# A change to a kernel

A Trainium2 kernel in Tile. Each change is traced through the code before it is run; then its result is given, and at the end why.

## The inputs

From the reference program:

~~~python
D_MODEL = 1024
BATCH = 1
SEQ = 1024
DEPTH = 1
CHUNK = 64
W_LRU = D_MODEL
LRU_HEADS = 16
LRU_HEAD_DIM = W_LRU // LRU_HEADS
CONV_WIDTH = 4
LRU_C = 8.0
W_POOL = D_MODEL
POOL_WINDOWS = (2, 4, 8, 16)
POOL_GROUPS = len(POOL_WINDOWS)
POOL_GROUP_DIM = W_POOL // POOL_GROUPS
LN_EPS = 1e-5
DEEPNORM_ALPHA = (2.0 * DEPTH) ** 0.25
DEEPNORM_BETA = (8.0 * DEPTH) ** -0.25
IN_WIDTH = 2 * W_LRU + 2 * W_POOL + 2 * D_MODEL
kernel_name = "hybrid_rglru_multiscale_pool_gated"
_drawn_inputs = setup_inputs
def setup_inputs(seed: int = 0) -> dict:
    key = jax.random.key(seed)
    ks = jax.random.split(key, 20)
    f32 = jnp.float32
    x = jax.random.normal(ks[0], (BATCH, SEQ, D_MODEL), f32)
    w_in = jax.random.normal(ks[1], (DEPTH, D_MODEL, IN_WIDTH), f32) * D_MODEL ** -0.5
    b_in = 0.01 * jax.random.normal(ks[2], (DEPTH, IN_WIDTH), f32)
    conv_w = jax.random.normal(ks[3], (DEPTH, CONV_WIDTH, W_LRU), f32) * CONV_WIDTH ** -0.5
    conv_b = 0.01 * jax.random.normal(ks[4], (DEPTH, W_LRU), f32)
    w_rgate = jax.random.normal(ks[5], (DEPTH, LRU_HEADS, LRU_HEAD_DIM, LRU_HEAD_DIM), f32) * LRU_HEAD_DIM ** -0.5
    b_rgate = 0.01 * jax.random.normal(ks[6], (DEPTH, W_LRU), f32)
    w_igate = jax.random.normal(ks[7], (DEPTH, LRU_HEADS, LRU_HEAD_DIM, LRU_HEAD_DIM), f32) * LRU_HEAD_DIM ** -0.5
    b_igate = 0.01 * jax.random.normal(ks[8], (DEPTH, W_LRU), f32)
    a_c = jax.random.uniform(ks[9], (DEPTH, W_LRU), f32, 0.9, 0.999)
    sig = a_c ** (1.0 / LRU_C)
    lru_lambda = jnp.log(sig) - jnp.log1p(-sig)
    w_pool = jax.random.normal(ks[10], (DEPTH, POOL_GROUPS, POOL_GROUP_DIM, POOL_GROUP_DIM), f32) * POOL_GROUP_DIM ** -0.5
    b_pool = 0.01 * jax.random.normal(ks[11], (DEPTH, W_POOL), f32)
    pool_scale = 1.0 + 0.1 * jax.random.normal(ks[12], (DEPTH, W_POOL), f32)
    w_proj_a = jax.random.normal(ks[13], (DEPTH, W_LRU, D_MODEL), f32) * (W_LRU ** -0.5 * DEEPNORM_BETA)
    w_proj_b = jax.random.normal(ks[14], (DEPTH, W_POOL, D_MODEL), f32) * (W_POOL ** -0.5 * DEEPNORM_BETA)
    w_out = jax.random.normal(ks[15], (DEPTH, D_MODEL, D_MODEL), f32) * (D_MODEL ** -0.5 * DEEPNORM_BETA)
    b_out = 0.01 * jax.random.normal(ks[16], (DEPTH, D_MODEL), f32)
    ln_gain = 1.0 + 0.02 * jax.random.normal(ks[17], (DEPTH, D_MODEL), f32)
    ln_bias = 0.02 * jax.random.normal(ks[18], (DEPTH, D_MODEL), f32)
    return {"x": x, "w_in": w_in, "b_in": b_in, "conv_w": conv_w, "conv_b": conv_b,
            "w_rgate": w_rgate, "b_rgate": b_rgate, "w_igate": w_igate, "b_igate": b_igate,
            "lru_lambda": lru_lambda, "w_pool": w_pool, "b_pool": b_pool, "pool_scale": pool_scale,
            "w_proj_a": w_proj_a, "w_proj_b": w_proj_b, "w_out": w_out, "b_out": b_out,
            "ln_gain": ln_gain, "ln_bias": ln_bias}
def setup_inputs(seed=0):
    import zlib
    import numpy as np
    out = dict(_drawn_inputs(seed))
    spreads = {}
    factors = {'b_in': 8.0,
     'conv_b': 8.0,
     'w_rgate': 2.686,
     'b_rgate': 200.0,
     'b_igate': 200.0,
     'b_pool': 8.0,
     'pool_scale': 6.966,
     'b_out': 6.838,
     'ln_gain': 23.812,
     'ln_bias': 24.028}
    for name, (base, spread) in spreads.items():
        noise = np.random.default_rng([zlib.crc32(name.encode()), seed]).standard_normal(out[name].shape)
        drawn = base * np.exp(spread * noise) if base else spread * noise
        out[name] = __import__('jax').numpy.asarray(drawn.astype(out[name].dtype))
    for name, factor in factors.items():
        out[name] = (out[name] * factor).astype(out[name].dtype)
    return out
~~~

## The kernel

This version passes the check below. Parts that the changes do not touch are left out, as marked.

~~~python
import re
from contextlib import ExitStack, contextmanager
import numpy as np
from numpy.lib.stride_tricks import as_strided
import concourse.bass as bass
import concourse.tile as tile
from concourse import mybir
from concourse._compat import with_exitstack
F32 = mybir.dt.float32
F32R = mybir.dt.float32r
AF = mybir.ActivationFunctionType
ALU = mybir.AluOpType
P = 128
S = 1024
D = 1024
NK = D // P
H = 512
ALPHA = 2.0 ** 0.25
LRU_C = 8.0
EPS = 1e-5
WINDOWS = (2, 4, 8, 16)
PAD = 16
WARM = 8
NW = 10
NR = 4
NWORK = 10
BANDWIDTH = {"SP": 270e3, "POOL": 120e3}
LATEST = 40.0
SWITCH = 4.0
HOLD = 0.3
LEAD = 25.0
POOL3 = 3
SOON = 2.0
SHORT = ("ps", "e")
SHORT_LATEST = 1.0
AHEAD_OF = {"k": 6, "e": 2, "gr": 1, "x": 2}
C_BIN = 0
C_CONVB = 48
C_CONVW = 56
C_BR = 88
C_BI = 96
C_LAM = 104
C_BP = 112
C_PS = 120
NPC = 128
class Ref:
    def __init__(self, tile_, v, chain=()):
        self.tile, self.v, self.chain = tile_, v, chain
    @property
    def shape(self):
        return self.v.shape
    def _view(self, v, name, *a, **k):
        return Ref(self.tile, v, self.chain + ((name, a, k),))
    def __getitem__(self, key):
        return self._view(self.v[key], "__getitem__", key)
    def bitcast(self, dt):
        return self._view(self.v, "bitcast", dt)
    def unsqueeze(self, i):
        return self._view(np.expand_dims(self.v, i), "unsqueeze", i)
    def to_broadcast(self, shape):
        return self._view(np.broadcast_to(self.v, shape), "to_broadcast", shape)
# ... lines 62 to 85 left out
    def offset(self):
        return self.v.__array_interface__["data"][0] - Ref.base.__array_interface__["data"][0]
    def region(self):
        f = self.tile.width
        r0, c0 = divmod(self.offset(), f)
        rn, bits = 0, 1 << c0
        for n, st in sorted(zip(self.v.shape, self.v.strides), key=lambda x: x[1]):
            if st >= f:
                rn += (n - 1) * (st // f)
            elif st and n > 1:
                one, bits = bits, 0
                for k in range(n):
                    bits |= one << k * st
        return r0, r0 + rn, bits
    def place(self):
        t = self.tile.placed()
        for name, a, k in self.chain:
            t = getattr(t, name)(*a, **k)
        return t
class Slot:
    def __init__(self, pool, shape, dt, tag, name):
        self.pool, self.args, self.tag, self.name = pool, (list(shape), dt), tag, name
        self.width = shape[-1] if pool.dram else int(np.prod(shape[1:]))
        self.rows = int(np.prod(shape)) // self.width
        self.real, self.users, self.writes, self.reads = None, [], [], []
        self.held, self.left, self.end = False, 0, 0.0
    def placed(self):
        if self.real is None:
            self.real = self.pool.real.tile(*self.args, tag=self.tag or self.name, name=self.name)
        return self.real
class Pool:
    def __init__(self, real, bufs, dram):
        self.real, self.bufs, self.dram = real, bufs, dram
        self.tags = {}
    def tile(self, shape, dt, tag=None, name=None):
        t = Slot(self, shape, dt, tag, name)
        strides = np.cumprod([1] + list(shape[:0:-1]))[::-1]
        return Ref(t, as_strided(Ref.base, shape, strides))
class Task:
    __slots__ = ("i", "eng", "op", "args", "kw", "outs", "ins", "deps", "users", "time", "wait", "table", "due",
                 "start", "end", "left", "ready", "chain", "dma", "new", "late")
class Plan:
    TABLES = {AF.Sigmoid: {"sig"}, AF.Tanh: {"sig", "exp", "silu"}, AF.Exp: {"exp"}, AF.Sqrt: {"sqrt"}, AF.Silu: {"silu"}}
    def __init__(self, tc):
        self.tc, self.tasks, self.chained, self.last, self.late = tc, [], [set()], {}, LATEST
        for name, eng in (("tensor", "PE"), ("vector", "DVE"), ("scalar", "ACT"), ("gpsimd", "POOL"), ("sync", "SP")):
            setattr(self, name, Engine(self, name, eng))
    @contextmanager
    def in_order(self, *engines):
        self.chained.append(set(engines))
        yield
        self.chained.pop()
    @contextmanager
    def within(self, us):
        self.late, late = us, self.late
        yield
        self.late = late
    def add(self, name, eng, op, args, kw):
        t = Task()
        t.late = self.late
        t.i, t.eng, t.op, t.args, t.kw = len(self.tasks), eng, (name, op), args, kw
        refs = [a for a in list(args) + list(kw.values()) if isinstance(a, Ref)]
        out = args[0]
        t.outs = [out] if isinstance(out, Ref) else []
        t.ins = refs[1:] if t.outs else refs
        t.deps, t.users, t.new = set(), [], []
        add = kw.get("accum_op") is not None or (op == "matmul" and not kw.get("start"))
        for refs, write in ((t.ins, False), (t.outs, True)):
            for r in refs:
                s = r.tile
                if t.i not in s.users[-1:]:
                    s.users.append(t.i)
                a0, a1, b = g = r.region()
                for old in ((s.writes, s.reads) if write else (s.writes,)):
                    for (c0, c1, d), j in old:
                        if j != t.i and c0 <= a1 and a0 <= c1 and d & b:
                            t.deps.add(j)
                if write:
                    for old in (s.writes, s.reads):
                        old[:] = [x for x in old if not (a0 <= x[0][0] and x[0][1] <= a1 and x[0][2] & b == x[0][2])]
                (s.writes if write else s.reads).append((g, t.i))
                if write and s.tag and not s.pool.dram:
                    t.new.append(s)
        t.chain = self.last.get(eng) if eng in ("PE", "POOL") or any(eng in c for c in self.chained) else None
        self.last[eng] = t.i
        self.cost(t, add)
        self.tasks.append(t)
    def cost(self, t, add):
        name, op = t.op
# ... lines 175 to 177 left out
        if op == "dma_start":
            size = 4 * int(np.prod(out.shape))
            t.dma = size / BANDWIDTH[t.eng]
            t.time = 1.05 if t.eng == "POOL" else 0.07
            t.wait = t.time + 1.9 + t.dma
        elif t.eng == "PE":
            rows = t.args[1].shape[0]
            t.time = (n / 2400 + 0.016) * (0.5 if rows < P else 1.0)
            t.wait = t.time + 0.2
        elif t.eng == "ACT":
            func = t.args[2] if op == "activation" else None
            t.table = self.TABLES.get(func)
            t.time = 0.105 + n * 0.00093 if op == "activation" and func is not AF.Identity else 0.12 + n * 0.00083
            t.wait = t.time + 0.14
        elif t.eng == "DVE":
            if op == "tensor_tensor_scan":
                t.time = 0.06 + n * 0.0021
            elif op in ("tensor_scalar", "memset"):
                t.time = 0.07 + n * (0.00076 if out.tile.name.startswith("xc") else 0.00054)
            elif op == "bn_stats":
                t.time = 0.56
            elif op == "scalar_tensor_tensor" and isinstance(t.args[2], Ref) and n == S:
                t.time = 1.30
            else:
                t.time = 0.065 + n * 0.001045
            t.wait = t.time + 0.14
        else:
            t.time = 0.15 + n * 0.002
            t.wait = t.time + 0.1
    def order(self):
        T = self.tasks
        for t in T:
            for j in t.deps:
                T[j].users.append(t.i)
        clock, pos = 1.5, []
        ideal = {}
        for t in T:
            if t.eng == "PE":
                ideal[t.i] = clock
                clock += t.time
            pos.append(clock)
        for t in reversed(T):
            short = t.eng != "PE" and any(r.tile.tag in SHORT for r in t.ins)
            t.due = ideal.get(t.i, pos[t.i] + (SHORT_LATEST if short else t.late))
            for u in t.users:
                t.due = min(t.due, T[u].due - t.wait)
        tags = {}
        for t in T:
            t.left, t.ready, t.start = len(t.deps), 0.0, None
            for s in t.new:
                if s.left == 0:
                    s.left = len(s.users)
                    tags.setdefault(s.tag, ([0.0] * s.pool.bufs, []))[1].append(s)
        free = {e: 0.0 for e in ("PE", "DVE", "ACT", "POOL", "SP")}
        waiting = {e: [] for e in free}
        pe = [t for t in T if t.eng == "PE"]
        state = {"table": None, "SP": 0.0, "POOL": 0.0, "pe": 0}
        def slots(t, now, commit=False):
            when = now
            for s in t.new:
                if not s.held:
                    times, queue = tags[s.tag]
                    ahead = queue.index(s)
                    if ahead >= AHEAD_OF.get(s.tag, 1) or len(times) <= ahead:
                        return None
                    when = max(when, sorted(times)[ahead])
                    if commit:
                        s.held = True
                        queue.remove(s)
                        times.remove(max((x for x in times if x <= now), default=min(times)))
            return when
        def begin(t, now):
            slots(t, now, True)
            if t.table and state["table"] not in t.table:
                now += 1.29
                state["table"] = min(t.table)
            t.start = now
            free[t.eng] = now + t.time
            if t.dma:
                state[t.eng] = max(now + t.time + 1.2, state[t.eng]) + t.dma
                t.end = state[t.eng] + 0.7
            else:
                t.end = now + t.wait
            for u in t.users:
                u = T[u]
                u.left -= 1
                u.ready = max(u.ready, now + t.time if u.eng == t.eng and not t.dma else t.end)
                if u.left == 0 and u.eng != "PE":
                    waiting[u.eng].append(u)
            for r in {x.tile: x for x in t.outs + t.ins}:
                r.left -= 1
                r.end = max(r.end, t.end)
                if r.left == 0 and r.tag and not r.pool.dram:
                    tags[r.tag][0].append(r.end)
        for t in T:
            if t.left == 0 and t.eng != "PE":
                waiting[t.eng].append(t)
        now, done = 0.0, 0
        while done < len(T):
            moved = True
            while moved:
                moved = False
                while state["pe"] < len(pe) and pe[state["pe"]].left == 0:
                    t = pe[state["pe"]]
                    when = slots(t, max(free["PE"], t.ready))
# ... lines 283 to 323 left out
            if done < len(T):
                if not times:
                    raise RuntimeError("stuck at %.1f: %s" % (now, [(t.op, t.args[0].tile.name if isinstance(t.args[0], Ref) else "", t.i) for e in waiting for t in waiting[e]][:20] + [[(k, len(v[0]), [s.name for s in v[1][:3]]) for k, v in tags.items()], T[pe[state["pe"]].i].args[0].tile.name]))
                now = min(times)
        return sorted(T, key=lambda t: (t.start, t.i))
    def emit(self):
        order = self.order()
        nc = self.tc.nc
        with self.tc.manual_schedule():
            for t in order:
                a = [x.place() if isinstance(x, Ref) else x for x in t.args]
                k = {n: x.place() if isinstance(x, Ref) else x for n, x in t.kw.items()}
                getattr(getattr(nc, t.op[0]), t.op[1])(*a, **k)
class Engine:
    def __init__(self, plan, name, eng):
        self.plan, self.name, self.eng = plan, name, eng
    def __getattr__(self, op):
        return lambda *a, **k: self.plan.add(self.name, self.eng, op, a, k)
@with_exitstack
def layer_kernel(ctx: ExitStack, tc: tile.TileContext, xq, x, w_in, par, wg, w_pool, wpa, wpb, w_out, rows, out):
    nc = Plan(tc)
    def pool(name, bufs, space=None):
        kw = {} if space is None else {"space": space}
        return Pool(ctx.enter_context(tc.tile_pool(name=name, bufs=bufs, **kw)), bufs, space is bass.MemoryType.DRAM)
    const = pool("const", 1)
# ... lines 349 to 356 left out
    def xt(name, dt=F32R, shape=(P, 2, H)):
        return xpool.tile(list(shape), dt, tag="x", name=name)
    def wt(name, dt=F32R, shape=(P, 2, H)):
        return wpool.tile(list(shape), dt, tag="w", name=name)
    def rt(name, dt=F32, shape=(P, 2, H)):
        return rpool.tile(list(shape), dt, tag="r", name=name)
    def kt(name, dt=F32, w=S):
        return kpool.tile([P, w], dt, tag="k", name=name)
    def et(name):
        return epool.tile([P, H], F32, tag="e", name=name)
    def bank(name):
        return psum.tile([P, H], F32, tag="ps", name=name)
    HALF = [slice(0, H), slice(H, S)]
    V, A = nc.vector, nc.scalar
    par_sb = const.tile([P, NPC], F32, name="par_sb")
    def pcol(base, c):
        return par_sb[:, base + c:base + c + 1]
    def split(raw, hi, lo):
        A.copy(hi, raw)
        V.tensor_tensor(lo, raw, hi.bitcast(F32), ALU.subtract)
    def passes(ps, w, m, first, last):
        (wh, wl), (mh, ml) = w, m
        for i, (a, b) in enumerate(((wh, mh), (wh, ml), (wl, mh))):
            nc.tensor.matmul(ps, a, b, start=first and i == 0, stop=last and i == 2, skip_group_check=True)
    KQ = 4
    class Weights:
        def __init__(self, name, w1, w2):
            self.name, self.out, self.tiles = name, {}, {}
            self.ra, self.rb = rt(f"ra_{name}"), rt(f"rb_{name}")
            nc.sync.dma_start(self.ra, w1)
            nc.sync.dma_start(self.rb, w2)
        def pair(self, tag, js):
            hi, lo = self.tiles[tag] = wt(f"{tag}h_{self.name}"), wt(f"{tag}l_{self.name}")
            for i, j in enumerate(js):
                self.out[j] = (hi[:, i, :], lo[:, i, :])
            return hi, lo
        def split(self, tag, raw, js):
            split(raw, *self.pair(tag, js))
        def sums75(self, t=None):
            self.sb = self.rb if t is None else t
            V.tensor_tensor(self.sb[:, 1, :], self.rb[:, 0, :], self.rb[:, 1, :], ALU.add)
            V.tensor_tensor(self.sb[:, 0, :], self.ra[:, 0, :], self.rb[:, 0, :], ALU.add)
        def sums63(self, t=None):
            self.sa = self.ra if t is None else t
            V.tensor_tensor(self.sa[:, 0, :], self.sb[:, 1, :], self.ra[:, 0, :], ALU.add)
            V.tensor_tensor(self.sa[:, 1, :], self.sa[:, 0, :], self.ra[:, 1, :], ALU.add)
        def split4(self):
            hl = wt(f"wd_{self.name}")
            split(self.rb[:, 1, :], hl[:, 0, :], hl[:, 1, :])
            self.out[4] = (hl[:, 0, :], hl[:, 1, :])
        def step(self, js):
            if js == "12":
                self.split("wa", self.ra, (1, 2))
            elif js == "75":
                self.sums75()
                self.split("wb", self.sb, (7, 5))
            elif js == "63":
                self.sums63()
                self.split("wc", self.sa, (6, 3))
            elif js == "63 apart":
                self.sums63(rt(f"sa_{self.name}"))
                self.split("wc", self.sa, (6, 3))
            else:
                self.split4()
    def product(ps, w, X, j, first, last):
        for q in range(KQ):
            sl = slice(q * P, (q + 1) * P)
            passes(ps, (w[j][0][:, sl], w[j][1][:, sl]), X[j][q], first and q == 0, last and q == KQ - 1)
    class Group:
        def __init__(self, name, w, X, *takes):
            self.name, self.w, self.X, self.takes = name, w, X, takes
        def mul(self, ps, j, first, last):
            product(ps, self.w, self.X, j, first, last)
        def copied(self, n, ps):
            t = et(f"{n}_{self.name}")
            A.copy(t, ps)
            return t
        def take(self, i, *args):
            self.takes[i](*args)
        def m1(self):
            self.a = bank(f"a_{self.name}")
            self.mul(self.a, 1, True, False)
            self.t1 = self.copied("m1", self.a)
        def m2(self):
            e = bank(f"e_{self.name}")
            self.mul(e, 2, True, True)
            self.take(0, e, self.t1)
        def m6(self):
            self.mul(self.a, 6, False, False)
            self.u2 = self.copied("u2", self.a)
        def m7(self):
            self.c = bank(f"c_{self.name}")
            self.mul(self.c, 7, True, False)
            self.t7 = self.copied("m7", self.c)
        def m5(self):
            self.mul(self.a, 5, False, False)
            self.take(3, self.a, self.t7)
        def m4(self):
            self.mul(self.c, 4, False, True)
            self.take(2, self.c, self.u2)
        def m3(self):
            self.mul(self.a, 3, False, True)
            self.take(1, self.a)
        def sums(self, between):
            self.m7()
            between()
            self.a = bank(f"a_{self.name}")
            self.mul(self.a, 6, True, False)
            self.u2 = self.copied("u2", self.a)
            self.m4()
            self.m5()
        def rest1(self):
            b = bank(f"b_{self.name}")
            self.mul(b, 1, True, True)
            self.t1 = self.copied("m1", b)
            self.takes[4](self.t1)
        def rest3(self):
            self.mul(self.a, 3, False, True)
            self.take(1, self.a, self.t1)
    XA, ZA, XB, ZB, GA, GB = (8 * i for i in range(6))
    order = [("G", 0)]
    for c in range(6):
        order += [("A", c), ("G", c + 1)]
    order += [("A", 6), ("G", 7), ("A", 7)] + [("B", c) for c in range(NK)]
    def blocks_of(kind, c):
        if kind == "A":
            return XA + c, ZA + c
        if kind == "B":
            return XB + c, ZB + c
        sec = GA if c < 4 else GB
        return sec + c % 4, sec + c % 4 + 4
    def weights_steps(i):
        kind, c = order[i]
        n1, n2 = blocks_of(kind, c)
        return Weights(f"{kind}{c}", w_in[n1], w_in[n2])
    def load_group(i):
        w = weights_steps(i)
        for js in ("4", "75", "63 apart", "12") if i >= len(order) - 2 else ("12", "4", "75", "63"):
            w.step(js)
        return w.out
    gw = {}
    def load_g(c):
        raw = gpool.tile([P, P], F32, tag="gr", name=f"gr{c}")
        hi = gpool.tile([P, P], F32R, tag="gh", name=f"gh{c}")
        lo = gpool.tile([P, P], F32R, tag="gl", name=f"gl{c}")
        nc.sync.dma_start(raw, wg[c])
        split(raw, hi, lo)
        gw[c] = hi, lo
    HEAD = [slice(0, 64), slice(64, 128)]
    LO, HI = HEAD
    sc_a = const.tile([P, 8], F32, name="sc_a")
    sc_t = const.tile([P, 8], F32, name="sc_t")
    nps = const.tile([P, 8], F32, name="nps")
    def both(t, m1):
        for sl in HALF:
            V.tensor_tensor(t[:, sl], t[:, sl], m1, ALU.add)
    y_d = {n: dram.tile([NK, P, S], F32, tag=f"y{n}", name=f"y{n}") for n in "ab"}
    def negative(c):
        return HALF[1 if c < KQ else 0]
    def store_y(n, c, y):
        nc.sync.dma_start(y_d[n][c], y)
    jobs = []
    pace = const.tile([P, 32], F32, name="pace")
    paced = const.tile([P, 32], F32, name="paced")
    def run_jobs(n, i=None, t=None):
        if jobs and i is not None:
            A.copy(pace[:, i:i + 1], t[:, 0:1])
            nc.gpsimd.tensor_copy(paced[:, i:i + 1], pace[:, i:i + 1])
        for _ in range(min(n, len(jobs))):
            jobs.pop(0)()
    def add_to(t, u):
        nc.gpsimd.dma_start(t, u, accum_op=ALU.add, max_dma_last_dim=2048)
    def summed(name, *terms):
        t = dram.tile([KQ, P, H], F32, tag=name, name=name)
        jobs.append(lambda: nc.gpsimd.dma_start(t, terms[0]))
        for u in terms[1:]:
            jobs.append(lambda: add_to(t, u))
        return t
    def weight_sums(n, w):
        a11, a12, a21, a22 = (w[KQ * i:KQ * i + KQ, :, KQ * k:KQ * k + KQ, :].rearrange("n p k m -> n p (k m)")
                              for i in range(2) for k in range(2))
        p1 = summed(f"p1{n}", a21, a22)
        p3 = summed(f"p3{n}", a11, a21)
        p2 = summed(f"p2{n}", a11, p1)
        src["w", n] = {1: a11, 2: a12, 4: a22, 5: p1, 6: p2, 7: p3, 3: summed(f"p4{n}", a12, p2)}
    def input_sums1(n):
        b11, b12 = (y_d[n][0:KQ, :, sl] for sl in HALF)
        t1 = summed(f"t1{n}", b11, b12)
        src["x", n] = {1: b11, 5: t1, 7: summed(f"t3{n}", b12), 6: summed(f"t2{n}", t1), 4: summed(f"t4{n}", t1)}
    def input_sums2(n):
        b21, b22 = (y_d[n][KQ:, :, sl] for sl in HALF)
        for j, u in ((6, b22), (7, b22), (4, b22), (4, b21)):
            jobs.append(lambda j=j, u=u: add_to(src["x", n][j], u))
        src["x", n].update({2: b21, 3: b22})
    src = {}
    def a_outputs(c):
        xp, zt = kt(f"xp{c}", w=S + 3), kt(f"z{c}")
        V.memset(xp[:, 0:3], 0.0)
        def c11(ps, m1):
            V.scalar_tensor_tensor(xp[:, 3:3 + H], ps, pcol(C_BIN + XA, c), m1, ALU.add, ALU.add)
        def c12(ps, rest=None):
            if rest is None:
                A.activation(xp[:, 3 + H:], ps, AF.Identity, bias=pcol(C_BIN + XA, c))
            else:
                V.scalar_tensor_tensor(xp[:, 3 + H:], ps, pcol(C_BIN + XA, c), rest, ALU.add, ALU.add)
        def c21(ps, u2):
            V.tensor_tensor(zt[:, HALF[0]], ps, u2, ALU.add)
        def c22(ps, m7):
            V.tensor_tensor(zt[:, HALF[1]], ps, m7, ALU.add)
        def c2(m1):
            both(zt, m1)
        return (xp, zt), (c11, c12, c21, c22, c2)
    def a_front(c, xp, zt):
        xc = kt(f"xc{c}")
        V.tensor_scalar(xc, xp[:, 0:S], pcol(C_CONVW, 4 * c), pcol(C_CONVB, c), ALU.mult, ALU.add)
        for j in range(1, 4):
            V.scalar_tensor_tensor(xc, xp[:, j:j + S], pcol(C_CONVW, 4 * c + j), xc, ALU.mult, ALU.add)
        xh, xl = kt(f"xch{c}", F32R), kt(f"xcl{c}", F32R)
        split(xc, xh, xl)
        A.activation(zt, zt, AF.Silu, bias=pcol(C_BIN + ZA, c), scale=-1.0)
        return xc, xh, xl
    def a_gates(c, xc, xh, xl, sz):
        gh, gl = gw[c]
        if c + 1 < NK:
            load_g(c + 1)
        r, i = kt(f"r{c}"), kt(f"i{c}")
        for h in range(2):
            pg = [bank(f"ps_g{c}_{h}_{n}") for n in range(2)]
            for k, (w, m) in enumerate(((gh, xh), (gh, xl), (gl, xh))):
                for n in range(2):
                    nc.tensor.matmul(pg[n], w[HEAD[n], :], m[HEAD[n], HALF[h]], start=k == 0, stop=k == 2)
            for t, half, ps, s, cb in ((r, LO, pg[0], LO, C_BR), (r, HI, pg[1], HI, C_BR),
                                       (i, LO, pg[0], HI, C_BI), (i, HI, pg[1], LO, C_BI)):
                A.activation(t[half, HALF[h]], ps[s], AF.Sigmoid, bias=par_sb[s, cb + c:cb + c + 1])
        a = kt(f"a{c}")
        A.activation(a, r, AF.Exp, scale=sc_a[:, c:c + 1])
        t = r
        A.activation(t, r, AF.Tanh, scale=sc_t[:, c:c + 1])
        V.tensor_tensor(i, i, xc, ALU.mult)
        V.scalar_tensor_tensor(i, a, 1.0, i, ALU.add, ALU.mult)
        V.scalar_tensor_tensor(a, a, 1.0, t, ALU.add, ALU.mult)
        V.tensor_scalar(a, a, -1.0, 1.0, ALU.mult, ALU.add)
        A.activation(t, t, AF.Sqrt)
        V.tensor_tensor(i, i, t, ALU.mult)
        hs = t
        V.tensor_tensor_scan(hs, a, i, 0.0, ALU.mult, ALU.add)
        V.tensor_tensor(hs, hs, sz, ALU.mult)
        A.mul(hs[:, negative(c)], hs[:, negative(c)], -1.0)
        store_y("a", c, hs)
        if c == KQ - 1:
            input_sums1("a")
        elif c == NK - 1:
            input_sums2("a")
    sg_d = {sec: dram.tile([NK, P, S], F32, tag=f"sg{sec}", name=f"sg{sec}") for sec in (GA, GB)}
    def g_outputs(sec, d):
        t = [kt(f"sg{sec}_{d + 4 * i}") for i in range(2)]
        def done(i, h, src, scale):
            A.activation(t[i][:, HALF[h]], src, AF.Sigmoid, bias=pcol(C_BIN + sec, d + 4 * i), scale=scale)
        def c11(ps, m1):
            V.tensor_tensor(t[0][:, HALF[0]], ps, m1, ALU.add)
        def c12(ps, rest=None):
            if rest is not None:
                V.tensor_tensor(rest, ps, rest, ALU.add)
                ps = rest
            done(0, 1, ps, 1.0)
        def c21(ps, u2):
            V.tensor_tensor(t[1][:, HALF[0]], ps, u2, ALU.add)
        def c22(ps, m7):
            V.tensor_tensor(t[1][:, HALF[1]], ps, m7, ALU.add)
        def store(i):
            nc.sync.dma_start(sg_d[sec][d + 4 * i], t[i])
        def finish():
            done(0, 0, t[0][:, HALF[0]], 1.0)
            store(0)
            A.activation(t[1], t[1], AF.Sigmoid, bias=pcol(C_BIN + sec, d + 4), scale=-1.0)
            store(1)
        def plain(i, ps):
            for h in range(2):
                done(i, h, ps[h], 1.0)
            store(i)
        def c2(m1):
            both(t[1], m1)
        finish.plain = plain
        return finish, (c11, c12, c21, c22, c2)
    rcnt = const.tile([P, PAD], F32, name="rcnt")
    for t in range(PAD):
        nc.gpsimd.memset(rcnt[:, t:t + 1], 1.0 / (t + 1))
    mixed = [None] * NK
    szb = [None] * NK
    def b_outputs(c):
        xp, zt = kt(f"xbp{c}", w=S + PAD), kt(f"zb{c}")
        V.memset(xp[:, 0:PAD], 0.0)
        def c11(ps, m1):
            V.scalar_tensor_tensor(xp[:, PAD:PAD + H], ps, pcol(C_BIN + XB, c), m1, ALU.add, ALU.add)
        def c12(ps, rest=None):
            if rest is None:
                A.activation(xp[:, PAD + H:], ps, AF.Identity, bias=pcol(C_BIN + XB, c))
            else:
                V.scalar_tensor_tensor(xp[:, PAD + H:], ps, pcol(C_BIN + XB, c), rest, ALU.add, ALU.add)
        def c21(ps, u2):
            V.tensor_tensor(zt[:, HALF[0]], ps, u2, ALU.add)
        def c22(ps, m7):
            V.tensor_tensor(zt[:, HALF[1]], ps, m7, ALU.add)
        def c2(m1):
            both(zt, m1)
        return (xp, zt), (c11, c12, c21, c22, c2)
    def b_front(c, xp, zt):
        win = WINDOWS[c // 2]
        cur, step, lo = xp, 1, 0
        n = 0
        while step < win:
            nxt = kt(f"sum{n}_{c}", w=S + PAD)
            lo += step
            V.tensor_tensor(nxt[:, lo:], cur[:, lo:], cur[:, lo - step:S + PAD - step], ALU.add)
            cur, step, n = nxt, step * 2, n + 1
            yield
        m = cur[:, PAD:]
        e = win - 1
        V.tensor_tensor(m[:, 0:e], m[:, 0:e], rcnt[:, 0:e], ALU.mult)
        V.tensor_tensor(m[:, 0:e], m[:, 0:e], xp[:, PAD:PAD + e], ALU.subtract)
        V.scalar_tensor_tensor(m[:, e:], m[:, e:], 1.0 / win, xp[:, PAD + e:], ALU.mult, ALU.subtract)
        yield
        mh, ml = kt(f"mixh{c}", F32R), kt(f"mixl{c}", F32R)
        split(m, mh, ml)
        mixed[c] = (mh, ml)
        A.activation(zt, zt, AF.Silu, bias=pcol(C_BIN + ZB, c), scale=-1.0)
        szb[c] = zt
    wp = {}
    def load_wp(g):
        raw = epool.tile([P, 2, 2 * P], F32, tag="e", name=f"wpr{g}")
        hl = wt(f"wp{g}")
        nc.sync.dma_start(raw, w_pool[g].rearrange("(k p) d -> p k d", p=P))
        r2 = raw.rearrange("p k d -> p (k d)")
        split(r2, hl[:, 0, :], hl[:, 1, :])
        wp[g] = hl
    def b_pool(g):
        hl = wp[g]
        for m in range(2):
            c = 2 * g + m
            y = szb[c]
            for h in range(2):
                ps = bank(f"ps_pool{c}_{h}")
                for k in range(2):
                    sl = slice(k * 2 * P + m * P, k * 2 * P + (m + 1) * P)
                    mh, ml = mixed[2 * g + k]
                    passes(ps, (hl[:, 0, sl], hl[:, 1, sl]), (mh[:, HALF[h]], ml[:, HALF[h]]), k == 0, k == 1)
                V.scalar_tensor_tensor(y[:, HALF[h]], ps, pcol(C_BP, c), y[:, HALF[h]], ALU.add, ALU.mult)
            for sl in HALF:
                A.mul(y[:, sl], y[:, sl], nps[:, c:c + 1] if sl == negative(c) else pcol(C_PS, c))
            store_y("b", c, y)
        if g == 1:
            input_sums1("b")
    begin = ctx.enter_context(ExitStack())
    pass
    warm = kt("warm", F32R, H)
    V.memset(warm.bitcast(F32), 0.0)
    psw = bank("ps_warm")
    for i in range(WARM):
        nc.tensor.matmul(psw, warm[:, 0:P], warm, start=True, stop=True)
    first = blocks_of(*order[0])
    wr, wh, wl = [[f(f"{t}{n}") for n in range(2)] for t, f in
                  (("w0r", lambda n: wt(n, F32)), ("w0h", wt), ("w0l", wt))]
    xr = [[kt(f"xr{q}_{i}", F32) for i in range(2)] for q in range(KQ)]
    x13 = [[xt(f"x13{t}{q}") for t in "hl"] for q in range(KQ)]
    x2 = [xt(f"x2_{q}") for q in range(KQ)]
    xb = [xt(f"xb_{q}") for q in range(KQ)]
    def w0_part(t, n, a, b):
        return t[n].rearrange("p h (k m) -> p h k m", m=P)[:, :, a:b, :]
    def dma_w0(n, a, b):
        nc.sync.dma_start(w0_part(wr, n, a, b), w_in[first[n]].rearrange("p (h k) m -> p h k m", h=2)[:, :, a:b, :])
    def split_w0(n, a, b):
        split(*(w0_part(t, n, a, b) for t in (wr, wh, wl)))
    def dma_x(q, i, sl=slice(0, S)):
        nc.sync.dma_start(xr[q][i][:, sl], xq[q, i][:, sl])
    def quarter(q, kh, h):
        if kh == h:
            return x13[q][0][:, kh, :], x13[q][1][:, kh, :]
        t = x2[q] if kh else xb[q]
        return t[:, 0, :], t[:, 1, :]
    raws = {(0, 0): (0, 0), (1, 1): (0, 1), (0, 1): (1, 0), (1, 0): (1, 1)}
    def split_x(q, kh, h):
        i, p = raws[kh, h]
        split(xr[q][i][:, HALF[p]], *quarter(q, kh, h))
    ps0 = [[bank(f"ps_s{n}_{h}") for h in range(2)] for n in range(2)]
    def mm0(q, kh, h, n):
        sl = slice(q * P, (q + 1) * P)
        passes(ps0[n][h], (wh[n][:, kh, sl], wl[n][:, kh, sl]), quarter(q, kh, h),
               q == 0 and kh == h, q == KQ - 1 and kh != h)
    dma_w0(0, 0, 1)
    dma_x(0, 0, HALF[0])
    dma_w0(1, 0, 1)
    dma_x(0, 0, HALF[1])
    dma_x(0, 1, HALF[0])
    dma_x(0, 1, HALF[1])
    dma_w0(0, 1, KQ)
    dma_x(1, 0)
    dma_w0(1, 1, KQ)
    dma_x(1, 1)
    for q in range(2, KQ):
        dma_x(q, 0)
        dma_x(q, 1)
    nc.sync.dma_start(par_sb, par)
    X = {j: [None] * KQ for j in range(1, 8)}
    t13, t24 = [None] * KQ, [None] * KQ
    for q in range(KQ):
        X[1][q], X[2][q], X[3][q] = quarter(q, 0, 0), quarter(q, 1, 0), quarter(q, 1, 1)
    x57 = [[xt(f"x57{t}{q}") for t in "hl"] for q in range(KQ)]
    x64 = [[xt(f"x64{t}{q}") for t in "hl"] for q in range(KQ)]
    for q in range(KQ):
        for i, (a, b) in enumerate(((5, 6), (7, 4))):
            X[a][q] = (x57[q][0][:, i, :], x57[q][1][:, i, :])
            X[b][q] = (x64[q][0][:, i, :], x64[q][1][:, i, :])
    def hi(raw, t):
        A.copy(t, raw)
    def lo(raw, t, u):
        V.tensor_tensor(u, raw, t.bitcast(F32), ALU.subtract)
    def sum57(q):
        t13[q] = xt(f"t13_{q}", F32)
        r = xr[q][0].rearrange("p (i s) -> p i s", i=2)
        V.tensor_tensor(t13[q], r, xr[q][1][:, HALF[0]].unsqueeze(1).to_broadcast((P, 2, H)), ALU.subtract)
    def hi57(q):
        hi(t13[q], x57[q][0])
    def lo57(q):
        lo(t13[q], *x57[q])
    def sum6(q):
        t24[q] = wt(f"t24_{q}", F32)
        V.scalar_tensor_tensor(t24[q][:, 0, :], t13[q][:, 0, :], -1.0, xr[q][0][:, HALF[1]], ALU.mult, ALU.subtract)
    def sum4(q):
        V.scalar_tensor_tensor(t24[q][:, 1, :], t24[q][:, 0, :], -1.0, xr[q][1][:, HALF[1]], ALU.mult, ALU.subtract)
    def hi64(q, i):
        hi(t24[q][:, i, :], x64[q][0][:, i, :])
    def lo64(q, i):
        lo(t24[q][:, i, :], *(t[:, i, :] for t in x64[q]))
    def parts(q, between=None):
        r = xr[q][0].rearrange("p (i s) -> p i s", i=2)
        todo = [(r, *x13[q])] + [(xr[q][raws[p][0]][:, HALF[raws[p][1]]], *quarter(q, *p)) for p in ((0, 1), (1, 0))]
        if between is not None:
            split(*todo.pop(0))
            between()
        for raw, t, u in todo:
            hi(raw, t)
        for raw, t, u in todo:
            lo(raw, t, u)
        for kh, h in ((0, 0), (1, 1), (0, 1), (1, 0)):
            for n in range(2):
                mm0(q, kh, h, n)
    def each(f, qs, *a):
        for q in qs:
            f(q, *a)
# ... lines 806 to 809 left out
        if kh == h == 0:
            split_w0(1, 0, 1)
        mm0(0, kh, h, 1)
    split_w0(0, 1, KQ)
    parts(1, lambda: split_w0(1, 1, KQ))
    w = weights_steps(1)
    lower, upper = (0, 1), (2, 3)
    each(sum57, lower)
    parts(2)
    each(hi57, lower)
    each(lo57, lower)
    parts(3)
    hi(w.ra, w.pair("wa", (1, 2))[0])
    each(sum57, upper)
    lo(w.ra, *w.tiles["wa"])
    w.sums75(wt("sb_A0", F32))
    w.sums63()
    each(hi57, upper)
    each(lo57, upper)
    w.split("wb", w.sb, (7, 5))
    w.split("wc", w.sa, (6, 3))
    each(sum6, lower)
    each(sum6, upper)
    outs = g_outputs(GA, 0)[0]
    tiles0, takes0 = a_outputs(0)
    g = Group("A0", w.out, X, *takes0)
    f5 = bank("f_A0")
    each(hi64, lower, 0)
    g.m1()
    g.m2()
    outs.plain(0, ps0[0])
    g.mul(f5, 5, True, False)
    t5 = g.copied("m5", f5)
    outs.plain(1, ps0[1])
    each(lo64, lower, 0)
    w.split4()
    g.m7()
    g.mul(f5, 3, False, True)
    each(hi64, upper, 0)
    each(lo64, upper, 0)
    V.tensor_tensor(t5, t5, g.t7, ALU.add)
    each(sum4, lower)
    each(hi64, lower, 1)
    each(lo64, lower, 1)
    each(sum4, upper)
    g.m6()
    each(hi64, upper, 1)
    each(lo64, upper, 1)
    g.take(1, f5, g.u2)
    g.take(3, g.a, t5)
    g.m4()
    begin.close()
    lam = par_sb[:, C_LAM:C_LAM + 8]
    sp = const.tile([P, 8], F32, name="sp")
    y = const.tile([P, 8], F32, name="sp_y")
    z = const.tile([P, 8], F32, name="sp_z")
    z2 = const.tile([P, 8], F32, name="sp_z2")
    acc = const.tile([P, 8], F32, name="sp_acc")
    nl = const.tile([P, 8], F32, name="sp_nl")
    nc.vector.tensor_scalar(nl, lam, -1.0, None, ALU.mult)
    nc.vector.tensor_tensor(y, lam, nl, ALU.min)
    nc.scalar.activation(y, y, AF.Exp)
    nc.vector.tensor_scalar(z, y, 2.0, None, ALU.add)
    nc.vector.reciprocal(z, z)
    nc.vector.tensor_tensor(z, z, y, ALU.mult)
    nc.vector.tensor_tensor(z2, z, z, ALU.mult)
    nc.vector.memset(acc, 2.0 / 19.0)
    for n in range(17, 0, -2):
        nc.vector.tensor_tensor(acc, acc, z2, ALU.mult)
        nc.vector.tensor_scalar(acc, acc, 2.0 / n, None, ALU.add)
    nc.vector.tensor_tensor(acc, acc, z, ALU.mult)
    nc.vector.scalar_tensor_tensor(sp, nl, 0.0, acc, ALU.max, ALU.add)
    nc.vector.tensor_scalar(nps, par_sb[:, C_PS:C_PS + 8], -1.0, None, ALU.mult)
    nc.vector.tensor_scalar(sc_a, sp, -LRU_C, None, ALU.mult)
    nc.vector.tensor_scalar(sc_t, sp, 0.5 * LRU_C, None, ALU.mult)
    load_g(0)
    prev_m3 = prev_end = None
    due, last, ends, W = {}, [], [], {}
    weight_sums("a", wpa)
    weight_sums("b", wpb)
    for i in range(1, len(order)):
        kind, c = order[i]
        if i + 1 < len(order):
            W[i + 1] = load_group(i + 1)
        if kind == "B" and c % 2 == 1:
            load_wp(c // 2)
        if i == 1:
            tiles = tiles0
        elif kind == "A":
            tiles, takes = a_outputs(c)
        elif kind == "B":
            tiles, takes = b_outputs(c)
        else:
            finish, takes = g_outputs(GA if c < 4 else GB, c % 4)
        if i > 1:
            g = Group(f"{kind}{c}", W.pop(i), X, *takes)
        def between():
            for f in due.pop(i, []):
                f()
            if prev_m3:
                prev_m3()
            if prev_end:
                prev_end()
        if i == 1:
            prev_m3 = None
        elif i >= len(order) - 2:
            g.sums(between)
            prev_m3 = None
            last.append(g)
        else:
            g.m1()
            g.m2()
            g.m7()
            between()
            g.m6()
            g.m4()
            g.m5()
            prev_m3 = g.m3
        if i >= 2:
            run_jobs(1 if kind == "A" else 2, i, g.t7)
        if kind == "A":
            def prev_end(c=c, tiles=tiles, i=i):
                front = a_front(c, *tiles)
                due.setdefault(i + 2, []).append(lambda: a_gates(c, *front, tiles[1]))
        elif kind == "B":
            def prev_end(c=c, tiles=tiles, i=i):
                for _ in b_front(c, *tiles):
                    pass
                if c % 2 == 1:
                    due.setdefault(i + 2, []).append(lambda: b_pool(c // 2))
        else:
            prev_end = finish
        if i >= len(order) - 2:
            ends.append((c, *tiles))
            prev_end = None
    merge = ctx.enter_context(ExitStack())
    steps = [("a", j) for j in (1, 2, 6, 5, 3, 7, 4)] + [("b", j) for j in (1, 2, 6, 7, 5, 4, 3)]
    KEEP = {"a": {6: 0, 5: 1}, "b": {6: 0, 7: 1}}
    ops, sgs = {}, {}
    def load(i, t):
        if i >= len(steps):
            return
        n, j = steps[i]
        for k in range(2):
            raw = (rt if t == "x" else wt)(f"{t}{n}{j}r{k}", F32)
            nc.sync.dma_start(raw, src[t, n][j][2 * k:2 * k + 2].rearrange("g p c -> p g c"))
            ops.setdefault(i, []).append((raw,))
    def cast(i, k):
        if i >= len(steps):
            return
        raw, = ops[i][k]
        high, low = ops[i][k] = [xt(f"o{p}{i}_{k}") for p in "hl"]
        if k >= 2 and steps[i][1] in (2, 6):
            A.mul(high, raw, -1.0)
            V.scalar_tensor_tensor(low, raw, -1.0, high.bitcast(F32), ALU.mult, ALU.subtract)
        else:
            split(raw, high, low)
    DONE = {("a", 2): (0, 0), ("a", 7): (KQ, 1), ("a", 4): (KQ, 0), ("a", 3): (0, 1),
            ("b", 2): (0, 0), ("b", 5): (KQ, 1), ("b", 4): (KQ, 0), ("b", 3): (0, 1)}
    def load_sg(i):
        if i >= len(steps) or steps[i] not in DONE:
            return
        n, j = steps[i]
        d, h = DONE[n, j]
        sgs[i] = []
        for k in range(2):
            t = xt(f"sgl{n}{j}_{k}", F32)
            nc.sync.dma_start(t, sg_d[GA if n == "a" else GB][d + 2 * k:d + 2 * k + 2, :, HALF[h]].rearrange("g p c -> p g c"))
            sgs[i] += [t[:, 0, :], t[:, 1, :]]
    sums, mh, ml = {}, {}, {}
    HOMES = {2: (kt, kt), 5: (kt, xt), 4: (xt, rt), 3: (xt, xt)}
    def of(t, d, h):
        return t[d // 2, h][:, d % 2, :]
    def split_m(j, d, h):
        if d % 2 == 0:
            for k, t in enumerate((mh, ml)):
                f = HOMES[j][k]
                t[d // 2, h] = f(f"m{k}{d}{h}", F32R) if f is not kt else f(f"m{k}{d}{h}", F32R).rearrange("p (g s) -> p g s", g=2)
        sign = 1.0 if d < KQ else -1.0
        A.mul(of(mh, d, h), of(sums, d, h), sign)
        V.scalar_tensor_tensor(of(ml, d, h), of(sums, d, h), sign, of(mh, d, h).bitcast(F32), ALU.mult, ALU.subtract)
    wo = {}
    raw_wo = {}
    def load_wo(e, p):
        raw_wo[e, p] = kt(f"wor{e}_{p}").rearrange("p (k n) -> p k n", k=2)
        nc.sync.dma_start(raw_wo[e, p], w_out[2 * p * P:2 * (p + 1) * P, e * H:(e + 1) * H].rearrange("(k p) n -> p k n", p=P))
    def cast_wo(e, p):
        h, l = ((wt if e == 0 else xt)(f"wo{t}{e}_{p}") for t in "hl")
        split(raw_wo.pop((e, p)), h, l)
        for k in range(2):
            wo[e, 2 * p + k] = (h[:, k, :], l[:, k, :])
    for i in range(2):
        for t in "xw":
            load(i, t)
    parts6 = [getattr(g, f) for f in ("rest1", "m2", "rest3") for g in last]
    for k, f in enumerate(parts6):
        f()
        if k >= 2:
            cast(0, k - 2)
    def fronts():
        for e in ends:
            yield from b_front(*e)
    for _ in fronts():
        pass
    CASTS = [("b", 1, 1), ("b", 1, 3), ("b", 6, 1), ("b", 7, 1)]
    for i, (n, j) in enumerate(steps):
# ... lines 1016 to 1024 left out
        X_, W_ = ([(hi_[:, k, :], lo_[:, k, :]) for hi_, lo_ in ops[i][o:o + 2] for k in range(2)] for o in (0, 2))
# ... lines 1026 to 1078 left out
    for s in range(NK):
# ... lines 1080 to 1083 left out
        stats.append(const.tile([P, 4 if s == NK - 1 else 2, 6], F32, name=f"stats{s}"))
    eps = const.tile([P, 1], F32, name="eps")
    nc.gpsimd.memset(eps, EPS)
    def o_mm(ps, s, e, ks, sl=slice(0, H)):
        for k in ks:
            wh, wl = (w[:, sl] for w in wo[e, k])
            h, c = divmod(s * P, H)
            a, b = (of(t, k, h)[:, c:c + P] for t in (mh, ml))
            for i, (l, r) in enumerate(((a, wh), (a, wl), (b, wh))):
                nc.tensor.matmul(ps, l, r, start=(k == 0 and i == 0), stop=(k == NK - 1 and i == 2))
    def o_evac(ps, s, lo, hi):
        w = D // stats[s].shape[1]
        nc.vector.tensor_tensor(zt[s][:, lo:hi], ps, zt[s][:, lo:hi], ALU.add)
        for c in range(lo, hi, w):
            nc.vector.bn_stats(stats[s][:, c // w, :], zt[s][:, c:c + w])
    def o_norm(s):
        mv = const.tile([P, 2], F32, name=f"mv{s}")
        sd = const.tile([P, 1], F32, name=f"sd{s}")
        nc.vector.bn_aggr(mv, stats[s])
        nc.scalar.activation(sd, mv[:, 1:2], AF.Sqrt, bias=eps)
        sls = [slice(e * H, (e + 1) * H) for e in range(2)]
        for sl in sls:
            nc.vector.scalar_tensor_tensor(zt[s][:, sl], zt[s][:, sl], mv[:, 0:1], g_row[:, sl], ALU.subtract, ALU.mult)
        nc.vector.reciprocal(sd, sd)
        for sl in sls:
            nc.vector.scalar_tensor_tensor(zt[s][:, sl], zt[s][:, sl], sd, be_row[:, sl], ALU.mult, ALU.add)
            nc.sync.dma_start(out[s * P:(s + 1) * P, sl], zt[s][:, sl])
# ... lines 1111 to 1126 left out
def kernel(x, w_in, b_in, conv_w, conv_b, w_rgate, b_rgate, w_igate, b_igate, lru_lambda, w_pool, b_pool,
# ... lines 1128 to 1133 left out
    def blocks(w):
        w = np.asarray(w)
        return np.ascontiguousarray(w.reshape(NK, P, -1, P).transpose(2, 1, 0, 3))
    def cols(v):
        return np.asarray(v).reshape(-1, P).T
# ... lines 1139 to 1166 left out
    args = [nc.dram_tensor(f"in_{n}", a.shape, mybir.dt.from_np(a.dtype), kind="ExternalInput").ap()
            for n, a in arrays.items()]
    o = nc.dram_tensor("out_0", (S, D), F32, kind="ExternalOutput")
# ... lines 1170 to 1174 left out
~~~

## The check

Each version is built for the chip and then run in the instruction-level simulator with its race detector on. The run must end, and the outputs must be finite and agree with the reference within bounds. A version can fail by a data race, a semaphore race, a deadlock, NaN or inf, wrong values, a read of memory that it has not written, or a refusal by the build. The simulator fills memory that was never written with NaN and refuses most reads of bytes that still belong to an earlier tile. Tile gives a tile its slot at its first write; tiles of one tag take their slots in the order in which the code first writes them, while other ready work may be reordered; a deadlock over slots is found when the kernel is built. The race detector takes semaphore waits and drains, with what follows from them, as order. Queue order serves between TensorE's matmuls and transposes, except in the row-tile case below; on another engine it does not order a compute instruction's write after an earlier compute instruction's read, whatever the distance. It also counts as data races, when nothing orders them, two engines on one PSUM bank and 32-partition quadrant, reads included; two matmuls from different row tiles of one tiling mode into one bank and quadrant; and two Pool instructions in which different Q7 cores both read or both write the same 16 partitions, the cores being counted from each operand's start partition. A wait on an engine's compute instruction covers its earlier compute instructions. Most reads of SBUF or PSUM bytes last written under another tensor's name are refused, padding included.

## Change 1, to the kernel above

~~~diff
--- before.py
+++ after.py
@@ -200,6 +200,8 @@
                 t.time = 1.30
             else:
                 t.time = 0.065 + n * 0.001045
+            if n < 64:
+                t.time = 0.2
             t.wait = t.time + 0.14
         else:
             t.time = 0.15 + n * 0.002
@@ -457,13 +459,14 @@
         def m3(self):
             self.mul(self.a, 3, False, True)
             self.take(1, self.a)
-        def sums(self, between):
+        def sums(self, between, heads):
             self.m7()
             between()
             self.a = bank(f"a_{self.name}")
             self.mul(self.a, 6, True, False)
             self.u2 = self.copied("u2", self.a)
             self.m4()
+            heads()
             self.m5()
         def rest1(self):
             b = bank(f"b_{self.name}")
@@ -489,9 +492,9 @@
         kind, c = order[i]
         n1, n2 = blocks_of(kind, c)
         return Weights(f"{kind}{c}", w_in[n1], w_in[n2])
-    def load_group(i):
-        w = weights_steps(i)
-        for js in ("4", "75", "63 apart", "12") if i >= len(order) - 2 else ("12", "4", "75", "63"):
+    def load_group(i, w=None, todo=("12", "4", "75", "63")):
+        w = w or weights_steps(i)
+        for js in ("4", "75", "63 apart", "12") if i >= len(order) - 2 else todo:
             w.step(js)
         return w.out
     gw = {}
@@ -706,6 +709,28 @@
             store_y("b", c, y)
         if g == 1:
             input_sums1("b")
+    lam = par_sb[:, C_LAM:C_LAM + 8]
+    sp, m, nl, y, z, z2, acc = (const.tile([P, 8], F32, name=n)
+                                for n in ("sp", "sp_m", "sp_nl", "sp_y", "sp_z", "sp_z2", "sp_acc"))
+    def softplus():
+        g = nc.gpsimd
+        V.scalar_tensor_tensor(m, lam, -1.0, lam, ALU.mult, ALU.min)
+        A.activation(y, m, AF.Exp)
+        g.tensor_tensor(nl, lam, m, ALU.add)
+        g.tensor_scalar(z, y, 2.0, None, ALU.add)
+        V.reciprocal(z, z)
+        g.tensor_tensor(z, z, y, ALU.mult)
+        g.tensor_tensor(z2, z, z, ALU.mult)
+        g.tensor_scalar(acc, z2, 2.0 / 19.0, 2.0 / 17.0, ALU.mult, ALU.add)
+        for n in range(15, 0, -2):
+            g.tensor_tensor(acc, acc, z2, ALU.mult)
+            g.tensor_scalar(acc, acc, 2.0 / n, None, ALU.add)
+        g.tensor_tensor(acc, acc, z, ALU.mult)
+        g.tensor_scalar(nl, nl, -0.5, None, ALU.mult)
+        g.tensor_tensor(sp, nl, acc, ALU.add)
+        g.tensor_scalar(nps, par_sb[:, C_PS:C_PS + 8], -1.0, None, ALU.mult)
+        g.tensor_scalar(sc_a, sp, -LRU_C, None, ALU.mult)
+        g.tensor_scalar(sc_t, sp, 0.5 * LRU_C, None, ALU.mult)
     begin = ctx.enter_context(ExitStack())
     pass
     warm = kt("warm", F32R, H)
@@ -756,6 +781,7 @@
         dma_x(q, 0)
         dma_x(q, 1)
     nc.sync.dma_start(par_sb, par)
+    softplus()
     X = {j: [None] * KQ for j in range(1, 8)}
     t13, t24 = [None] * KQ, [None] * KQ
     for q in range(KQ):
@@ -828,6 +854,8 @@
     each(lo57, upper)
     w.split("wb", w.sb, (7, 5))
     w.split("wc", w.sa, (6, 3))
+    w_next = weights_steps(2)
+    w_next.step("12")
     each(sum6, lower)
     each(sum6, upper)
     outs = g_outputs(GA, 0)[0]
@@ -852,44 +880,26 @@
     each(hi64, lower, 1)
     each(lo64, lower, 1)
     each(sum4, upper)
-    g.m6()
     each(hi64, upper, 1)
     each(lo64, upper, 1)
-    g.take(1, f5, g.u2)
-    g.take(3, g.a, t5)
-    g.m4()
     begin.close()
-    lam = par_sb[:, C_LAM:C_LAM + 8]
-    sp = const.tile([P, 8], F32, name="sp")
-    y = const.tile([P, 8], F32, name="sp_y")
-    z = const.tile([P, 8], F32, name="sp_z")
-    z2 = const.tile([P, 8], F32, name="sp_z2")
-    acc = const.tile([P, 8], F32, name="sp_acc")
-    nl = const.tile([P, 8], F32, name="sp_nl")
-    nc.vector.tensor_scalar(nl, lam, -1.0, None, ALU.mult)
-    nc.vector.tensor_tensor(y, lam, nl, ALU.min)
-    nc.scalar.activation(y, y, AF.Exp)
-    nc.vector.tensor_scalar(z, y, 2.0, None, ALU.add)
-    nc.vector.reciprocal(z, z)
-    nc.vector.tensor_tensor(z, z, y, ALU.mult)
-    nc.vector.tensor_tensor(z2, z, z, ALU.mult)
-    nc.vector.memset(acc, 2.0 / 19.0)
-    for n in range(17, 0, -2):
-        nc.vector.tensor_tensor(acc, acc, z2, ALU.mult)
-        nc.vector.tensor_scalar(acc, acc, 2.0 / n, None, ALU.add)
-    nc.vector.tensor_tensor(acc, acc, z, ALU.mult)
-    nc.vector.scalar_tensor_tensor(sp, nl, 0.0, acc, ALU.max, ALU.add)
-    nc.vector.tensor_scalar(nps, par_sb[:, C_PS:C_PS + 8], -1.0, None, ALU.mult)
-    nc.vector.tensor_scalar(sc_a, sp, -LRU_C, None, ALU.mult)
-    nc.vector.tensor_scalar(sc_t, sp, 0.5 * LRU_C, None, ALU.mult)
+    def first_rest(g=g):
+        g.m6()
+        g.take(1, f5, g.u2)
+        g.take(3, g.a, t5)
+        yield
+        g.m4()
+        yield
     load_g(0)
     prev_m3 = prev_end = None
-    due, last, ends, W = {}, [], [], {}
+    due, pools, last, ends, W = {}, {}, [], [], {}
     weight_sums("a", wpa)
     weight_sums("b", wpb)
     for i in range(1, len(order)):
         kind, c = order[i]
-        if i + 1 < len(order):
+        if i == 1:
+            W[2] = load_group(2, w_next, ("4", "75", "63"))
+        elif i + 1 < len(order):
             W[i + 1] = load_group(i + 1)
         if kind == "B" and c % 2 == 1:
             load_wp(c // 2)
@@ -903,9 +913,11 @@
             finish, takes = g_outputs(GA if c < 4 else GB, c % 4)
         if i > 1:
             g = Group(f"{kind}{c}", W.pop(i), X, *takes)
+        def heads(at=pools):
+            for f in at.pop(i, []):
+                f()
         def between():
-            for f in due.pop(i, []):
-                f()
+            heads(due)
             if prev_m3:
                 prev_m3()
             if prev_end:
@@ -913,16 +925,22 @@
         if i == 1:
             prev_m3 = None
         elif i >= len(order) - 2:
-            g.sums(between)
+            g.sums(between, heads)
             prev_m3 = None
             last.append(g)
         else:
             g.m1()
             g.m2()
+            if i == 2:
+                rest = first_rest()
+                next(rest)
             g.m7()
             between()
             g.m6()
+            if i == 2:
+                next(rest)
             g.m4()
+            heads()
             g.m5()
             prev_m3 = g.m3
         if i >= 2:
@@ -930,13 +948,16 @@
         if kind == "A":
             def prev_end(c=c, tiles=tiles, i=i):
                 front = a_front(c, *tiles)
-                due.setdefault(i + 2, []).append(lambda: a_gates(c, *front, tiles[1]))
+                def gates():
+                    with nc.within(LATEST if c < NK - 1 else 20.0):
+                        a_gates(c, *front, tiles[1])
+                due.setdefault(i + 2, []).append(gates)
         elif kind == "B":
             def prev_end(c=c, tiles=tiles, i=i):
                 for _ in b_front(c, *tiles):
                     pass
                 if c % 2 == 1:
-                    due.setdefault(i + 2, []).append(lambda: b_pool(c // 2))
+                    pools.setdefault(i + 2, []).append(lambda: b_pool(c // 2))
         else:
             prev_end = finish
         if i >= len(order) - 2:
~~~

### Trace

1. The hunks, in order.
   - `cost`: DVE operations with n < 64 get time 0.2. Estimate only.
   - `sums` takes `heads` and calls it between `m4` and `m5`.
   - `load_group` takes an existing `w` and a `todo` list.
   - `softplus()` is new: const tiles sp, m, nl, y, z, z2, acc of [128, 8], mostly on Pool, called after the `par_sb` load.
   - `w_next = weights_steps(2)` and its step "12" move before `sum6`: tags "r" (2 tiles) and "w" (2 tiles) are used earlier.
   - A0's `m6`, its two takes and its `m4` leave the prologue for the generator `first_rest`, resumed twice in iteration i = 2. Banks `a_A0`, `c_A0`, `f_A0` live longer.
   - The old softplus block goes.
   - `pools` is a second table beside `due`; `heads` drains either.
   - `gates` runs under `nc.within`.
   - `b_pool` is queued in `pools`.

2. Softplus arithmetic. `scalar_tensor_tensor(m, lam, -1.0, lam, mult, min)` gives min(-lam, lam) = -|lam|. `nl = lam + m` is 0 or 2·lam, and times -0.5 it is max(-lam, 0). `acc` starts as 2/19·z2 + 2/17, and the loop from 15 down to 1 continues the same series as the old block. The values agree.

3. Are its operands legal on Pool? All are fp32 [128, 8] in SBUF, starting at partition 0, none in PSUM, so the Trainium skill's rule that GpSimd cannot reach PSUM is respected. Core k then serves the same 16 partitions in every one of these instructions. `par_sb` is written by `nc.sync.dma_start(par_sb, par)` on the line above the call, so `lam` has a writer. Cross-engine edges (`m` from DVE, `y` from ACT, `z` through `V.reciprocal`) are accesses that Tile tracks. `sc_a`, `sc_t` and `nps` are declared before `softplus` is defined, and their readers come later.

4. Do the outer names `m`, `y`, `z` collide? `b_front` and `b_pool` assign their own `m` and `y` locally. `softplus` is called before any visible outer rebinding, so it sees the const tiles.

5. Tag "r": A0 uses ra and rb, and `w_next` uses ra and rb: four tiles against NR = 4, if that is the pool's size (the pool lines are left out). In iteration 1, `load_group(2, w_next, ("4","75","63"))` adds no "r" tile. Its steps need `w.sb` before `sums63`, and "75" precedes "63". Step "4" reads `rb[:, 1, :]` before `sums75` overwrites it. Step "12" has already read `ra`. The order holds.

6. Tag "w", with NW = 10: after the first block is freed, wa_A0 (2), wb_A0 (2), wc_A0 (2) and wa_G1 (2) leave two places for four `t24` tiles. The other two need wa_A0 freed, by `m1` and `m2`, whose inputs X[1] and X[2] do not depend on `t24`. Then wd_A0 needs wb_A0 freed by A0's products 5 and 7; these use X[5] and X[7] from `x57`, not `t24`. No cycle shows here. The part of `order` that is left out cannot be checked.

7. PSUM: at i = 2, banks a_A0, c_A0, f_A0, a_G1 and e_G1 are open, five of eight; after the first resume, f_A0 and a_A0 are released. The accumulating banks are separate tiles, so no `start` flag meets another group.

8. Now the split of A0 itself. Order at i = 2 (G1), by the printed lines:
   - `g.m1()`, `g.m2()`;
   - `next(rest)`: A0's `m6`, `g.take(1, f5, g.u2)`, `g.take(3, g.a, t5)`, then the first `yield`;
   - `g.m7()`;
   - `between()`;
   - `g.m6()`;
   - second `next(rest)`: A0's `m4`;
   - `g.m4()`, `heads()`, `g.m5()`.
   The default `g=g` binds A0's group, so the generator works on the right object.

9. Who consumes A0's outputs, and when? At i = 1 the kind is "A", so `prev_end` is the closure calling `a_front(0, *tiles0)`. At i = 2 `between()` runs `prev_end()`. Question: are all four output quarters traced by then? From `takes`, index 0 is c11 (xp lower half), 1 is c12 (xp upper half), 2 is c21 and 3 is c22.
   - c11 came from `g.m2()` in the prologue.
   - c12 and c22 came from the first `next(rest)`.
   - c21 is `self.take(2, self.c, self.u2)` inside `m4`, which runs only at the second `next(rest)`, after `between()`.

10. Does `a_front` need c21? Its last statement is `A.activation(zt, zt, AF.Silu, bias=pcol(C_BIN + ZA, c), scale=-1.0)`, over the full 1024 columns of `z0`. c21 is `V.tensor_tensor(zt[:, HALF[0]], ps, u2, ALU.add)`, the only writer of columns 0 to 511 of `z0`: c22 writes HALF[1], and c2 (`both`) is called only from `rest1`, for the last groups. In the version before, `g.m4()` stood in the prologue ahead of this.

11. Can the scheduler repair it? `Plan.add` builds dependencies only on earlier-traced tasks. When Silu is traced, `s.writes` of `z0` holds only c22's region; for the lower half there is no edge. When c21 is traced later, it writes a region that Silu has read and written, so c21 gets an edge onto Silu. The order is thus fixed as Silu first, c21 second, on every schedule.

12. What lies in those bytes? `z0` is a tag "k" tile, and its slot is taken at its first write, c22. Tiles requested under that tag before it are warm, eight xr, two sg tiles and xp0: twelve. The size of `kpool` is left out. A recycled slot holds an earlier tile's bytes in the lower half, whose read is refused; a fresh slot holds the NaN fill of memory never written. Both are reads that no writer of `z0` precedes. Afterwards c21 would also leave the lower half without Silu, giving a wrong gate, but that comes later.

13. Remaining places. For B groups, `b_pool` in `pools` is called by `heads()` after `m4` of iteration i+2, later than before, with `mixed` and `szb` already set. In `sums`, `heads` uses the same default table. `within` restores the lateness. `heads(at=pools)` reads `i` in the same iteration in which it is called. Nothing further stands out.

14. Forecast: the certain fault is the Silu of `a_front(0)` reading columns 0 to 511 of `z0` before c21, their only writer, because A0's `m4` was moved behind `between()`. The order is forced by c21's own edge. It is met early, at group 2, as a read of unwritten or foreign bytes; NaN or wrong values are only its later forms. A slot deadlock in the unseen scheduling lines remains possible but less likely.

Verdict before the run: it reads memory that it has not written, or goes out of bounds (chance of passing: 3 in 100).

### Result

The version read memory that it had not written, or went out of bounds.

~~~text
RuntimeError: Attempt to read data for sbuf tensor z0_564 (id: 103) accessed memory that's potentially conflicting with
  - xr2_0_111 (line 114, id: 15)
~~~

## Trying a fix

Steps 9 to 12 found it: `z0_564` (id 103) is read by A0's Silu before c21 writes its lower half; the bytes still belong to `xr2_0_111` (line 114, id 15). A0's `m4` can be traced before `between()`; resuming after `g.m7()` keeps the postponement.

~~~diff
--- before.py
+++ after.py
@@ -936,8 +936,8 @@
                 next(rest)
             g.m7()
+            if i == 2:
+                next(rest)
             between()
             g.m6()
-            if i == 2:
-                next(rest)
             g.m4()
             heads()
~~~

With c21 traced first, Silu depends on both writers of `z0`. On TensorE only A0's `m4` and G1's `m6` change places, since `between()` at i = 2 issues no matmul. `c_A0` and `u2_A0` end sooner, so no tag needs more tiles. Risk remains in the unseen scheduler lines and in later faults hidden by the early stop, such as the moved `b_pool` and the Pool softplus; neither shows one in the printed lines. Chance of passing: 88 in 100.

The patched version passed the check.

The run confirms that resuming A0's `m4` before `between()` ends the refused read, and that the moved `b_pool` and the Pool softplus pass with it; no hunk was tested alone, and the patched version was not run on a chip. This cures the fault: Silu is traced after both of its input writers. The patch gives up one product's worth of postponement, `m4` standing before G1's `m6`. No printed line shows another place to mend.

## Why change 1 failed

The deciding rule comes from the code: `Plan.add` makes edges only to tasks already traced, so trace order decides which of reader and writer goes first. Before the change, `g.m4()` stood in the prologue, ahead of any `a_front`, and that protected the Silu.

A chip would compute wrong values too (not run): the code makes Silu act on stale bytes, then c21 overwrites the lower half without Silu, giving a wrong gate.

The trace in hindsight. The forecast was right, by the right cause. Steps 9 to 11 decided it.

Step 10 is false in "the only writer of columns 0 to 511": the in-place Silu writes them as well; c21 is the only one that supplies its input. Step 14 repeats this with "their only writer". Step 10's "Its last statement" is also inexact: `return xc, xh, xl` follows the Silu. The conclusion is untouched.

Step 6 says "need" too strongly: a `t24` tile that has had its last read frees a tag "w" place as well. It also leaves out `sb_A0`, another tag "w" tile, which ends once `wb_A0` is split and `sums63` is done. Its "No cycle shows here" is untouched.

Step 12's "twelve" counts the tiles requested before `z0`. Slots go by first write, and in trace order G1's c11 writes an "sg" tile of tag "k" before c22 writes `z0`, which makes a thirteenth. The step's open choice is settled by the message: the slot was recycled. Steps 5, 6, 7 and 12 rested on left-out pool or scheduler lines. The slot deadlock left possible in step 14 did not occur: the build finished, and the patched version passes with the same early `w_next`.

To carry over. When part of a computation is moved later in a kernel that derives dependencies from trace order, check that each moved write is still traced before every reader that needs its value, for every part of a tile that the reader covers.
